# A change to a kernel

A Trainium2 kernel in Tile. Each change is traced through the code before it is run; then its result is given, and at the end why.

## The inputs

From the reference program:

~~~python
D_MODEL = 1024
BATCH = 1
SEQ = 256
DEPTH = 1
MIX_WIDTH = D_MODEL
RET_HEADS = 4
RET_DK = MIX_WIDTH // (2 * RET_HEADS)
RET_DV = MIX_WIDTH // (2 * RET_HEADS)
RET_WIDTH = RET_HEADS * RET_DV
RET_CHUNK = 128
DIFF_HEADS = 4
DIFF_DQK = MIX_WIDTH // (4 * DIFF_HEADS)
DIFF_DV = 2 * DIFF_DQK
DIFF_WIDTH = DIFF_HEADS * DIFF_DV
Q_BLOCK = 128
IN_SPLITS = [RET_HEADS * RET_DK, RET_HEADS * RET_DK, RET_WIDTH, RET_WIDTH,
             DIFF_HEADS * 2 * DIFF_DQK, DIFF_HEADS * 2 * DIFF_DQK, DIFF_WIDTH]
IN_COLS = sum(IN_SPLITS)
IN_OFFSETS = [int(o) for o in np.cumsum(IN_SPLITS)[:-1]]
PEER_HEADS = 8
PEER_TOPK = 16
N_KEYS = 128
N_EXPERTS = N_KEYS * N_KEYS
PEER_DQ = 256
PEER_TOKEN_BLOCK = 128
RMS_EPS = 1e-6
NEG_INF = -1e30
CHUNK = 64
EPS = 1e-6
A_HEADS = 8
A_DK = 128
A_DV = 128
A_QK = A_HEADS * A_DK
A_V = A_HEADS * A_DV
CONV_W = 4
CONV_CH = 2 * A_QK + A_V
B_HEADS = 8
B_DK = 128
B_DV = 128
B_K = B_HEADS * B_DK
B_V = B_HEADS * B_DV
P_HEADS = 8
P_DKEY = 256
def setup_inputs(seed=0):
    out = dict(first_inputs(seed))
    for name, value in second_inputs(seed + 1).items():
        if name != "x":
            out[name + "_2"] = value
    return out
def setup_inputs(seed=0):
    import zlib
    import numpy as np
    out = dict(_drawn_inputs(seed))
    spreads = {}
    factors = {'diff_lambda': 3.109,
     'a_onorm_2': 35.802,
     'b_lower_bound_2': 5.116,
     'b_onorm_2': 41.431,
     'final_norm_2': 22.877,
     'norm2_2': 13.837}
    for name, (base, spread) in spreads.items():
        noise = np.random.default_rng([zlib.crc32(name.encode()), seed]).standard_normal(out[name].shape)
        drawn = base * np.exp(spread * noise) if base else spread * noise
        out[name] = jnp.asarray(drawn.astype(out[name].dtype))
    for name, factor in factors.items():
        out[name] = (out[name] * factor).astype(out[name].dtype)
    return out
~~~

## The kernel

This version passes the check below. Parts that the changes do not touch are left out, as marked.

~~~python
from collections import deque
from contextlib import ExitStack, nullcontext
import numpy as np
import concourse.bass as bass
import concourse.tile as tile
from concourse import mybir
F32 = mybir.dt.float32
FR = mybir.dt.float32r
BF16 = mybir.dt.bfloat16
F16 = mybir.dt.float16
U32 = mybir.dt.uint32
I32 = mybir.dt.int32
ACTF = mybir.ActivationFunctionType
ALU = mybir.AluOpType
AX = mybir.AxisListType
PSUM = bass.MemoryType.PSUM
P = 128
T = 256
D = 1024
NC = 8
EPS = 1e-6
RAW, HI, LO = 3, 3, 3
SPLIT = 64
RET_H = 4
CONST_COLS = {}
def _constants():
# ... lines 27 to 46 left out
        lh.append(np.concatenate([mt, mt], axis=1))
# ... lines 48 to 60 left out
    al = np.zeros((P, 4, 384))
# ... lines 62 to 67 left out
    return np.ascontiguousarray(np.concatenate(cols, axis=1))
CONSTS = _constants()
class K:
    def __init__(self, tc, ins, ctx, plan):
        self.tc, self.nc, self.i = tc, tc.nc, ins
        self.fix = ctx.enter_context(tc.tile_pool(name="fix", bufs=1))
        self.ring = ctx.enter_context(tc.tile_pool(name="ring", bufs=1))
        self.ps = ctx.enter_context(tc.tile_pool(name="ps", bufs=1, space=PSUM))
        self.xh = self.fix.tile([P, NC, T], FR, name="xh")
        self.xl = self.fix.tile([P, NC, T], FR, name="xl")
        self.x = self.fix.tile([P, 2, D], F32, name="x")
        for tt in range(2):
            self.nc.sync.dma_start(out=self.x[:, tt, :], in_=ins["x"][tt])
        self.ident = self.const(self.fix, "ident")
        self.mhalf = self.fix.tile([P, 16], F32, name="mhalf")
        self.nc.vector.memset(self.mhalf, -0.5)
        self.plan = plan
        self.n_dma = self.n_cv = self.n_use = 0
# ... lines 86 to 91 stand in the diff
    def const(self, pool, name, late=False):
        a, b = CONST_COLS[name]
# ... lines 94 to 102 left out
    def bank(self, shape, dt=F32):
        tag = self.free.popleft()
        self.uid += 1
        t = self.ps.tile(shape, dt, tag=tag, name=f"b{tag}")
        return tag, t
# ... lines 108 to 112 left out
    def need(self, n):
        while len(self.free) < n:
            yield
    def done(self, tag):
        self.free.append(tag)
    def spread(self, out, name):
        self.fetch(out, self.i[name].to_broadcast([P, D]), True)
        return out
    def _dma(self):
        n = self.n_dma
        r = self.ring.tile([P, D], F32, tag="raw", name="raw", bufs=RAW)
        self.last_raw = self.nc.sync.dma_start(out=r, in_=self.plan[n]).ins
        self.raw[n] = r
        self.n_dma += 1
# ... lines 127 to 135 stand in the diff
                eng.tensor_tensor(out=l[:, a:b], in0=r[:, a:b], in1=h[:, a:b].bitcast(F32), op=ALU.subtract)
        self.hl[n] = (h, l)
        self.n_cv += 1
    def prefetch(self, ahead=2):
        end = len(self.plan)
        while self.n_cv < min(end, self.n_use + ahead):
            while self.n_dma < min(end, self.n_cv + RAW):
                self._dma()
# ... lines 144 to 149 stand in the diff
            self.prefetch(1)
        self.n_use += 1
        return self.hl.pop(n)
    def tile_ch(self, xh=None, xl=None, tag=None):
        xh, xl = (self.xh, self.xl) if xh is None else (xh, xl)
        h, l = self.weights()
        h = h.rearrange("p (c n) -> p c n", c=NC)
# ... lines 157 to 161 left out
        for c in range(NC):
            xc, yc = (xh[c], xl[c]) if isinstance(xh, list) else (xh[:, c, :], xl[:, c, :])
            for k, (a, b) in enumerate(((h, xc), (h, yc), (l, xc))):
# ... lines 165 to 170 stand in the diff
    def step(self, budget=1.5):
        self.spent -= budget
        while self.bg and self.spent < 0:
            try:
                self.spent += next(self.bg[0]) or 0.0
# ... lines 176 to 210 left out
        while not all(t in self.free for t in tags):
# ... lines 212 to 220 left out
    def acc_tile(self, tt, w, a, first, last, halves=(0, 1)):
        (h, l), (ah, al) = w, a
        ts = slice(tt * P, (tt + 1) * P)
# ... lines 224 to 238 left out
    def square(self, src, junk, acc):
        self.nc.scalar.activation(out=junk, in_=src, func=ACTF.Square, scale=D ** -0.5, accum_out=acc)
    def diagonal(self, out, r):
        self.nc.vector.tensor_scalar(out=out, in0=self.ident, scalar1=r, scalar2=None, op0=ALU.mult)
# ... lines 243 to 245 left out
    def rsqrt(self, out, m):
        return self.nc.gpsimd.tensor_tensor(out=out, in0=m, in1=self.mhalf[:, 0:1], op=ALU.pow)
    def columns(self):
        s = self.fix.tile([P, 8], F32, name="nrm", tag="nrm", bufs=2)
        return [s[:, n:n + 1] for n in range(8)]
    def transposed(self, tt, x, dr):
        nc = self.nc
# ... lines 253 to 292 stand in the diff
        x, s = self.x[:, tt, :], self.columns()
        for dh in range(2):
            hs = self.half(dh)
            self.add_half(tt, dh, None)
            self.square(x[:, hs], xn[:, hs], s[dh])
        for dh in range(2):
            hs = self.half(dh)
            nc.vector.tensor_tensor(out=xg[:, hs], in0=x[:, hs], in1=gn[:, hs], op=ALU.mult)
        nc.vector.tensor_scalar(out=s[4], in0=s[0], scalar1=s[1], scalar2=EPS, op0=ALU.add, op1=ALU.add)
        self.rsqrt(s[6], s[4])
        self.diagonal(xn[:, 0:P], s[6])
        self.transposed(tt, xg, xn[:, 0:P])
    def norm_twice(self, tt, scale, gb, gbn, xg, xgn, xn):
# ... lines 306 to 319 left out
        last = self.rsqrt(s[7], s[5])
# ... lines 321 to 330 left out
    def final(self, tt, scale, gb, xg, xn, out):
        nc = self.nc
        x, s = self.x[:, tt, :], self.columns()
        for dh in range(2):
            hs = self.half(dh)
            self.add_half(tt, dh, scale)
            self.square(x[:, hs], xn[:, hs], s[dh])
        for dh in range(2):
            hs = self.half(dh)
            nc.vector.tensor_tensor(out=xg[:, hs], in0=x[:, hs], in1=gb[:, hs], op=ALU.mult)
        nc.vector.tensor_scalar(out=s[4], in0=s[0], scalar1=s[1], scalar2=EPS, op0=ALU.add, op1=ALU.add)
        self.rsqrt(s[6], s[4])
        self.scaled(xn, xg, s[6])
        for dh in range(2):
            hs = self.half(dh)
            nc.sync.dma_start(out=out[tt][:, hs], in_=xn[:, hs])
BUD = [1.6, 1.6]
CUT = [0, 1024, 640]
# ... lines 349 to 355 stand in the diff
GS = 2.0 ** 15
def topk16(k, values, v16, i16):
# ... lines 358 to 363 left out
class Peer:
    def __init__(self, k, b, *gs):
        self.k, self.b, self.gs = k, b, gs
    def retrieve(self, tk, sc, st, it):
# ... lines 368 to 372 left out
        for tt in range(2):
# ... lines 374 to 400 left out
        for tt in range(2):
# ... lines 402 to 416 left out
            ts = slice(tt * P, (tt + 1) * P)
# ... lines 418 to 429 left out
    def gates(self):
        k, nc = self.k, self.k.nc
        pend = deque()
        for t0 in range(0, T, NB * OT):
            o1, *ow = [self.oh.tile([P, NB, P, OT], F16, name=n, tag=n, bufs=2) for n in ("o1", "ow0", "ow1")]
# ... lines 435 to 446 left out
            while len(pend) > NB * OT // TB or (pend and t0 + NB * OT >= T):
# ... lines 448 to 453 left out
                ts = slice(t1, t1 + TB)
# ... lines 455 to 473 left out
    def run(self, after):
        k, nc = self.k, self.k.nc
        b = self.b
        with ExitStack() as es:
# ... lines 478 to 486 left out
            tks = k.tc.tile_pool(name=f"tk{b}", bufs=1)
            tk = tks.__enter__()
            self.a0 = ap0.tile([P, SPLIT, T], F32, name="a0")
            nc.vector.tensor_copy(out=self.iota, in_=k.const(tk, "iota").unsqueeze(2).to_broadcast([P, P, OT]))
            skT = tk.tile([P, 16, P], F32, name="skT")
# ... lines 492 to 500 stand in the diff
                    nc.tensor.matmul(out=s[:, tt, :], lhsT=q[:, tt * P:(tt + 1) * P], rhs=skT[:, hp, :], start=True, stop=True)
                yield 0.0
                sc = tk.tile([P, 2, P], F32, name="sc", bufs=3)
                nc.scalar.activation(out=sc, in_=s, func=ACTF.Copy)
                k.done(tag)
                yield 0.0
                for tt in range(2):
                    topk16(k, sc[:, tt, :], st[:, tt, hp], it[:, tt, hp])
# ... lines 509 to 518 stand in the diff
                        k.bg.remove(gen)
                k.step(1.0)
                k.prefetch()
            k.lo_cut = CUT[1]
            k.spawn(self.retrieve(tk, None, st, it))
            closed = False
            order = list(range(SPLIT, P)) + list(range(SPLIT))
            parts = deque()
            def act_parts(n):
                e = order[n]
                a = self.a0[:, e, :] if e < SPLIT else self.a1[:, e - SPLIT, :]
                tags = ("ah", "o1") if n < P - LAST else ("ow0", "ow1")
                h, l = (self.oh.tile([P, T], FR, name=t, tag=tag, bufs=2) for t, tag in zip(("ah", "al"), tags))
                nc.scalar.activation(out=h, in_=a, func=ACTF.Copy)
                nc.vector.tensor_tensor(out=l, in0=a, in1=h.bitcast(F32), op=ALU.subtract)
                if n < P - LAST:
                    parts.append((h, l))
                return h, l
            for e in range(P):
                if not closed and not k.bg:
                    tks.__exit__(None, None, None)
                    closed = True
                    self.a1 = pool("a1").tile([P, P - SPLIT, T], F32, name="a1")
                    k.spawn(self.gates())
                assert closed or e < SPLIT
                if e == P - EARLY:
                    k.drain()
                    act_parts(0)
                self.gelu(e, k.tile_ch())
                k.step(BUD[0])
                k.prefetch()
            k.lo_cut = CUT[2]
# ... lines 551 to 557 stand in the diff
                    nc.gpsimd.tensor_tensor(out=gs[1], in0=gs[0], in1=gs[1], op=ALU.mult)
                if n + 1 < P - LAST:
                    act_parts(n + 1)
                if n == P - LAST - 4:
                    for m in range(LAST):
                        last.append(act_parts(P - LAST + m))
                a, w = parts.popleft(), k.weights()
# ... lines 565 to 580 stand in the diff
        if next(g, "end") == "end":
            k.bg.remove(g)
def transposed(k, pool, src, name, tag, bufs=1, out=None):
    yield from k.need(1)
    bt, ps = k.bank([P, 2, P])
    for tt in range(2):
        k.nc.tensor.transpose(out=ps[:, tt, :], in_=src[:, tt * P:(tt + 1) * P], identity=k.ident)
    yield
    v = out if out is not None else pool.tile([P, 2, P], F32, name=name, tag=tag, bufs=bufs)
# ... lines 590 to 598 stand in the diff
            wait()
        w, a = k.weights(), (ch[:, c, :], cl[:, c, :])
        if n < len(order) - last:
# ... lines 602 to 612 stand in the diff
    nc = k.nc
# ... lines 614 to 625 stand in the diff
        cl = pool.tile([P, 8, T], FR, name="cl")
        sg = pool.tile([P, 4, T], F32, name="sg")
        ready = set()
        def finish(c, bt, o):
# ... lines 630 to 635 left out
            on = pool.tile([P, 2, P], F32, name="on", tag="on", bufs=2)
# ... lines 637 to 645 left out
            if c < 4:
                y = pool.tile([P, T], F32, name="fy", tag="fy", bufs=2)
                nc.vector.tensor_tensor(out=y, in0=v, in1=sg[:, c, :], op=ALU.mult)
                nc.scalar.activation(out=ch[:, c, :], in_=y, func=ACTF.Copy)
                nc.vector.tensor_tensor(out=cl[:, c, :], in0=y, in1=ch[:, c, :].bitcast(F32), op=ALU.subtract)
            else:
                nc.scalar.activation(out=ch[:, c, :], in_=v, func=ACTF.Copy, scale=sub)
                nc.vector.scalar_tensor_tensor(out=cl[:, c, :], in0=v, scalar=sub, in1=ch[:, c, :].bitcast(F32),
# ... lines 654 to 661 stand in the diff
            for p in range(2):
                nc.tensor.matmul(out=s0[:, p, :], lhsT=q[:, p, 0:P], rhs=kk[:, 0:P], start=True, stop=True)
                nc.tensor.matmul(out=s1[:, p, :], lhsT=q[:, p, P:T], rhs=kk, start=True, stop=True)
# ... lines 665 to 677 left out
            for i, sc in enumerate((sc0, sc1)):
                for p in range(2):
                    nc.scalar.activation(out=sc[:, p, :], in_=sc[:, p, :], func=ACTF.Exp, bias=mx[:, 2 * i + p:2 * i + p + 1],
                                         accum_out=sm[:, i, p:p + 1])
# ... lines 682 to 694 left out
            at = pool.tile([P, 3, P], F32, name="at", tag="at", bufs=2)
# ... lines 696 to 732 left out
        for h in range(4):
            ps = k.tile_ch()
            s = pool.tile([P, T], F32, name="sig", tag="sig", bufs=2)
            sig = nc.scalar.activation(out=s, in_=ps, func=ACTF.Sigmoid).ins
            nc.vector.tensor_tensor(out=sg[:, h, :], in0=ps, in1=s, op=ALU.mult)
# ... lines 738 to 764 stand in the diff
                    if kind + n == "dq" and h == 2:
                        ret = k.const(pool, "ret", True).rearrange("p (h n) -> p h n", h=4)
                    if kind + n == "rq" and h == 0:
# ... lines 768 to 779 stand in the diff
def mix2(k):
    nc = k.nc
    with k.tc.tile_pool(name="m2", bufs=1) as pool:
        Mix2(k, pool).run()
class Mix2:
    def __init__(self, k, pool):
        self.k, self.pool, self.pin = k, pool, None
    def t(self, shape, name, dt=F32, tag=None, bufs=1):
        tag = tag or name
        return self.pool.tile(shape, dt, name=name, tag=tag, bufs=BUFS.get(tag, bufs))
# ... lines 790 to 792 left out
    def columns(self):
        k, nc, pool = self.k, self.k.nc, self.pool
        wr = k.w_ba
        wh = self.t([P, NC, 16], "bah", FR)
        wl = self.t([P, NC, 16], "bal", FR)
# ... lines 798 to 800 left out
        bt, ps = k.bank([16, T])
# ... lines 802 to 809 left out
        bt, ps = k.bank([P, 2, 16])
        for tt in range(2):
# ... lines 812 to 836 left out
        for _ in range(4):
# ... lines 838 to 846 left out
        bt, ps = k.bank([P, 3, H])
        for tt in range(2):
            nc.tensor.matmul(out=ps[:, tt, :], lhsT=self.triu, rhs=g[:, tt, :], start=True, stop=True)
        nc.tensor.matmul(out=ps[:, 2, :], lhsT=self.ones, rhs=g[:, 0, :], start=True, stop=True)
        gc = self.t([P, 2, H], "gc")
# ... lines 852 to 880 left out
        ps, done = k.tile_wide()
# ... lines 882 to 898 left out
        bt, ps = k.bank([P, 2, P])
        for tt in range(2):
# ... lines 901 to 911 left out
    def delta(self, g4):
# ... lines 913 to 935 left out
        dec = self.dec[g4]
        decc = self.t([P, 2, 4, P], "decc", tag="decc")
        for tt in range(2):
            nc.gpsimd.tensor_tensor(out=decc[:, tt], in0=dec[:, tt], in1=bc(ck[:, tt]), op=ALU.mult)
            nc.gpsimd.tensor_tensor(out=dec[:, tt], in0=dec[:, tt], in1=bc(rk[:, tt]), op=ALU.mult)
        for tt in range(2):
            nc.gpsimd.tensor_tensor(out=self.vs[:, tt, hsl], in0=self.vs[:, tt, hsl], in1=bc(irk[:, tt]), op=ALU.mult)
        nc.gpsimd.tensor_tensor(out=self.kt[:, 0, hsl], in0=self.kt[:, 0, hsl], in1=bc(kdr), op=ALU.mult)
# ... lines 944 to 956 stand in the diff
        X = self.t([P, 2, 4, P], "X")
        yield from self.blocks16(lt, X)
# ... lines 959 to 961 left out
        for lev in range(4, 7):
# ... lines 963 to 966 left out
            px = [k.bank([R, 4, P]) for tt in range(2)]
# ... lines 968 to 985 left out
            bt, ps = k.bank([P, 8, 64])
# ... lines 987 to 989 left out
            f = X.rearrange("p t h (b two s) -> p (t h b) two s", two=2, s=s)[:, :, 0, :]
            nc.vector.tensor_tensor(out=f, in0=f, in1=ps.rearrange("p h (b s) -> p (h b) s", s=s), op=ALU.subtract)
# ... lines 992 to 1003 stand in the diff
        u = self.t([P, 4, P], "u", tag="pm")
        yield from k.need(2)
        bt, ps = k.bank([P, 4, P])
        for n, h in enumerate(hs):
            nc.tensor.matmul(out=ps[:, n, :], lhsT=XT[:, 0, n, :], rhs=self.vs[:, 0, h, :], start=True, stop=True)
        bw, pw = k.bank([P, 4, P])
# ... lines 1010 to 1019 left out
        bt, ps = k.bank([P, 4, P])
# ... lines 1021 to 1029 left out
        o0, o1 = lt[:, 0], lt[:, 1]
# ... lines 1031 to 1034 left out
        bt, ps = k.bank([P, 4, P])
# ... lines 1036 to 1049 left out
        bt, ps = k.bank([P, 4, P])
# ... lines 1051 to 1056 left out
        for tt, o in enumerate((o0, o1)):
# ... lines 1058 to 1065 left out
        nc.vector.tensor_tensor(out=fq, in0=rq, in1=f.rearrange("p (a b) -> p a b", a=2), op=ALU.mult)
        for tt, o in enumerate((o0, o1)):
# ... lines 1068 to 1086 stand in the diff
        l8 = lt.rearrange("p t h n -> p (t h) n")
        x8 = X.rearrange("p t h n -> p (t h) n")
        S = self.t([P, 32, 32], "svS", tag="XT")
        nc.gpsimd.memset(S, 0.0)
        nc.gpsimd.memset(X, 0.0)
# ... lines 1092 to 1100 left out
        for b in range(2):
            bs = slice(16 * b, 16 * b + 16)
# ... lines 1103 to 1113 left out
        for b in range(2):
            bs = slice(16 * b, 16 * b + 16)
# ... lines 1116 to 1126 left out
    def hgrn(self, h):
# ... lines 1128 to 1131 left out
        kk = self.t([P, T], "hk", bufs=2)
# ... lines 1133 to 1139 left out
        bt, ps = k.bank([P, 2, P])
        for tt in range(2):
            ts = slice(tt * P, (tt + 1) * P)
# ... lines 1143 to 1147 left out
        last = lambda n: b[:, 64 * n + 63:64 * n + 64]
# ... lines 1149 to 1151 left out
        for n, (sc, bias) in enumerate(((-1.0, s01), (-1.0, last(1)), (1.0, None), (1.0, last(2)))):
            cs = slice(64 * n, 64 * n + 64)
# ... lines 1154 to 1159 left out
        bt, ps = k.bank([P, P])
# ... lines 1161 to 1165 left out
        for lev in range(6, -1, -1):
# ... lines 1167 to 1170 left out
            if lev == 6:
                for n in range(4):
                    cs = slice(64 * n, 64 * n + 64)
# ... lines 1174 to 1210 left out
        bt, o = k.bank([P, 2, P])
# ... lines 1212 to 1218 left out
        for tt in range(2):
# ... lines 1220 to 1222 left out
        on = self.t([P, 2, P], "hon", bufs=2)
# ... lines 1224 to 1228 left out
        bt, ps = k.bank([P, 2, P])
        for tt in range(2):
# ... lines 1231 to 1245 left out
        bt, pt = k.bank([P, 2, P])
        for tt in range(2):
# ... lines 1248 to 1252 left out
    def run(self):
        k, nc, pool = self.k, self.k.nc, self.pool
        self.ready = set()
        self.oah, self.oal = self.t([P, H, T], "oah", FR), self.t([P, H, T], "oal", FR)
# ... lines 1257 to 1263 left out
        self.dec = [self.t([P, 2, 4, P], f"dec{n}") for n in range(2)]
# ... lines 1265 to 1270 left out
        self.bi, self.sgb = self.t([P, 2, H, P], "bi"), self.t([P, H, T], "sgb")
        def after(n=1):
            for _ in range(n):
                pass_round(k, 10)
            k.prefetch()
        def silu(ps, out, scale=None):
            s = self.t([P, T], "ss", tag="c1")
            self.sigmoid(s, ps)
            if scale is None:
# ... lines 1280 to 1285 stand in the diff
            if kind == "c":
                self.conv(h, what)
            elif kind == "a":
# ... lines 1289 to 1304 left out
        with k.tc.issue_after(self.last_sigmoid):
            self.lnexp = k.ln_exp()
        for n in range(2):
            k.spawn(self.chain(n))
        for h in range(H):
            ps = k.tile_ch()
# ... lines 1311 to 1317 stand in the diff
        while not all(("delta", n) in self.ready for n in range(2)):
            pass_round(k, 10)
        self.ga, self.gb = ga, gb = self.t([P, H, T], "ga", tag="qc"), self.t([P, H, T], "gb", tag="kc")
        self.ob = [[self.t([P, 4, T], f"ob{a}{b}", FR, tag=t) for b, t in enumerate(tt)] for a, tt in enumerate((("X", "XT"), ("decc", "ob11")))]
        for n in range(2):
            k.spawn(self.out_chain(n))
# ... lines 1324 to 1333 left out
        self.ready.add("ya")
        while k.bg:
            pass_round(k, 10)
        mh, ml = self.t([P, H, T], "mh", FR, tag="kt"), self.t([P, H, T], "ml", FR, tag="fs")
        obh = [self.ob[c // 4][0][:, c % 4, :] for c in range(8)]
        obl = [self.ob[c // 4][1][:, c % 4, :] for c in range(8)]
# ... lines 1340 to 1346 stand in the diff
                nc.vector.tensor_tensor(out=y, in0=ps, in1=gb[:, j, :], op=ALU.mult)
# ... lines 1348 to 1370 stand in the diff
    def chain(self, n):
        for h in range(n, H, 2):
            yield from self.hgrn(h)
    def out_gate(self):
        while not all(("core", h) in self.ready for h in range(H)):
# ... lines 1376 to 1397 left out
def mix2_out_order():
    for j in range(10):
        if j < 8:
            yield "b", j
        if j > 1:
            yield "w", j - 2
# ... lines 1404 to 1410 stand in the diff
    v_order = list(range(SPLIT, P)) + list(range(SPLIT))
    plan = [i["w_in"][n] for n in range(28)] + [i["w_out"][n * P:(n + 1) * P] for n in MIX1_OUT]
    plan += [i["wq1"][n] for n in range(16)] + [i["u1"][n] for n in range(P)] + [i["v1"][:, n, :] for n in v_order]
    plan += [i["w_in_2"][n] for n in range(80)]
    plan += [i["w_branch_a_2"][n] for n in range(8)]
    for step in mix2_out_order():
        plan.append(i["w_branch_b_2"][step[1]] if step[0] == "b" else i["w_out_2"][step[1] * P:(step[1] + 1) * P])
    plan += [i["wq2"][n] for n in range(16)] + [i["u2"][n] for n in range(P)] + [i["v2"][:, n, :] for n in v_order]
    with ExitStack() as es:
        k = K(tc, ins, es, plan)
        mix1(k)
        Peer(k, 1, "final_norm_g", "norm1_2").run(k.norm_twice)
        mix2(k)
        Peer(k, 2, "final_norm_2").run(lambda *a: k.final(*a[:5], out))
# ... lines 1425 to 1453 stand in the diff
        "dt_bias_2": c(a["dt_bias_2"].reshape(1, 8)),
        "a_onorm_2": col(a["a_onorm_2"][0]),
        "b_lower_bound_2": c(a["b_lower_bound_2"].reshape(2, 8, P).transpose(2, 0, 1)),
        "b_onorm_2": col(a["b_onorm_2"][0]),
        "w_branch_a_2": _tiles(a["w_branch_a_2"][0]),
# ... lines 1459 to 1465 stand in the diff
        "final_norm_2": c(a["final_norm_2"].reshape(1, D)),
    }
def kernel(**inputs):
    import concourse.bacc as bacc
    from concourse.bass_utils import run_bass_kernel_spmd
    nc = bacc.Bacc("TRN2", target_bir_lowering=False, num_devices=1)
    arrays = {f"in_{n}_dram": v for n, v in _layout(inputs).items()}
    ins = {n[3:-5]: nc.dram_tensor(n, v.shape, mybir.dt.from_np(v.dtype), kind="ExternalInput").ap() for n, v in arrays.items()}
# ... lines 1474 to 1478 left out
~~~

## The check

Each version is built for the chip and then run in the instruction-level simulator with its race detector on. The run must end, and the outputs must be finite and agree with the reference within bounds. A version can fail by a data race, a semaphore race, a deadlock, NaN or inf, wrong values, a read of memory that it has not written, or a refusal by the build. The simulator fills memory that was never written with NaN and refuses most reads of bytes that still belong to an earlier tile. Tile gives a tile its slot at its first write; tiles of one tag take their slots in the order in which the code first writes them, while other ready work may be reordered; a deadlock over slots is found when the kernel is built.

## Change 1, to the kernel above

~~~diff
--- before.py
+++ after.py
@@ -86,6 +86,7 @@
         self.raw, self.hl = {}, {}
         self.free = deque(["y0", "y1", "y2", "y3", "g0", "g1"])
         self.lo_cut = D
+        self.place = {}
         self.uid = 0
         self.bg, self.later, self.spent = [], [], 0.0
         self.g = self.load(self.fix, "norm_mix_g", [NC])
@@ -127,9 +128,11 @@
     def _conv(self):
         n = self.n_cv
         r = self.raw.pop(n)
-        h = self.ring.tile([P, D], FR, tag="hi", name="hi", bufs=HI)
+        if n in self.place:
+            h, l = self.place.pop(n)
+        else:
+            h, l = (self.ring.tile([P, D], FR, tag=t, name=t, bufs=b) for t, b in (("hi", HI), ("lo", LO)))
         self.nc.scalar.activation(out=h, in_=r, func=ACTF.Copy)
-        l = self.ring.tile([P, D], FR, tag="lo", name="lo", bufs=LO)
         m = self.lo_cut
         for eng, a, b in ((self.nc.vector, 0, m), (self.nc.gpsimd, m, D)):
             if b > a:
@@ -144,6 +147,10 @@
             self._conv()
         while self.n_dma < min(end, self.n_cv + RAW):
             self._dma()
+    def hold(self, n, homes):
+        for m, pair in enumerate(homes):
+            assert self.n_use + n + m >= self.n_cv
+            self.place[self.n_use + n + m] = pair
     def weights(self):
         n = self.n_use
         if n not in self.hl:
@@ -165,6 +172,29 @@
                 self.nc.tensor.matmul(out=ps, lhsT=a[:, c, :], rhs=b,
                                       start=(c == 0 and k == 0), stop=(c == NC - 1 and k == 2))
         return ps
+    def tile_tok(self, tt, w, n, y):
+        h, l = w
+        ts = slice(tt * P, (tt + 1) * P)
+        todo = [(x, b, c2) for x, bs in ((self.xh, (h, l)), (self.xl, (h,))) for c2 in range(2) for b in bs]
+        for m, (x, b, c2) in enumerate(todo):
+            self.nc.tensor.matmul(out=y, lhsT=x[:, 2 * n + c2, ts], rhs=b[:, c2 * 512:c2 * 512 + 512],
+                                  start=(n == 0 and m == 0), stop=(n == 3 and m == len(todo) - 1))
+    def seam(self, norms):
+        self.prefetch(3)
+        norms[0]()
+        ws = [self.weights() for _ in range(3)]
+        self.quads = [self.bank([P, 512])]
+        for n in range(3):
+            self.tile_tok(0, ws[n], n, self.quads[0][1])
+        norms[1]()
+        self.quads.append(self.bank([P, 512]))
+        for n in range(3):
+            self.tile_tok(1, ws[n], n, self.quads[1][1])
+            with self.tc.issue_after(self.last_act):
+                self.prefetch(n + 1)
+        w = self.weights()
+        for tt in range(2):
+            self.tile_tok(tt, w, 3, self.quads[tt][1])
     def spawn(self, gen):
         self.bg.append(gen)
         return gen
@@ -253,40 +283,39 @@
         ts = slice(tt * P, (tt + 1) * P)
         for c4 in range(2):
             tag, ps = self.bank([P, 4, P])
-            cs = slice(c4 * 4, c4 * 4 + 4)
             for c in range(4):
                 cc = c4 * 4 + c
                 nc.tensor.matmul(out=ps[:, c, :], lhsT=x[:, cc * P:(cc + 1) * P], rhs=dr, start=True, stop=True)
-            h = self.xh[:, cs, ts]
-            last = nc.scalar.activation(out=h, in_=ps, func=ACTF.Copy)
-            nc.vector.tensor_tensor(out=self.xl[:, cs, ts], in0=ps, in1=h.bitcast(F32), op=ALU.subtract)
+            for c in range(0, 4, 2):
+                cs = slice(c4 * 4 + c, c4 * 4 + c + 2)
+                h, v = self.xh[:, cs, ts], ps[:, c:c + 2]
+                last = nc.scalar.activation(out=h, in_=v, func=ACTF.Copy)
+                nc.vector.tensor_tensor(out=self.xl[:, cs, ts], in0=v, in1=h.bitcast(F32), op=ALU.subtract)
             self.done(tag)
         self.last_act = last.ins
-    def prefetch_behind(self, ahead=3):
-        with self.tc.issue_after(self.last_act):
-            self.prefetch(ahead)
-    def norm_first(self, g, xn):
+    def norm_first(self, tt, g, xn):
         nc = self.nc
-        banks = [self.bank([P, 2, 2, P]) for c2 in range(4)]
-        for tt in range(2):
-            x, s = self.x[:, tt, :], self.columns()
-            self.square(x[:, 512:D], xn[tt][:, 512:D], s[0])
-            nc.vector.scalar_tensor_tensor(out=xn[tt][:, 0:512], in0=x[:, 0:512], scalar=1.0 / D, in1=x[:, 0:512],
-                                           op0=ALU.mult, op1=ALU.mult, accum_out=s[1])
-            nc.vector.tensor_scalar(out=s[4], in0=s[0], scalar1=s[1], scalar2=EPS, op0=ALU.add, op1=ALU.add)
-            self.rsqrt(s[6], s[4])
-            dr = xn[tt][:, 0:P]
-            self.diagonal(dr, s[6])
-            for c in range(NC):
-                nc.tensor.matmul(out=banks[c // 2][1][:, c % 2, tt, :], lhsT=x[:, c * P:(c + 1) * P], rhs=dr, start=True, stop=True)
-        for c in range(NC):
-            tag, ps = banks[c // 2]
-            v, h = ps[:, c % 2].rearrange("p a b -> p (a b)"), self.xh[:, c, :]
-            last = nc.scalar.activation(out=h, in_=v, func=ACTF.Copy, scale=g[:, c:c + 1])
-            nc.vector.scalar_tensor_tensor(out=self.xl[:, c, :], in0=v, scalar=g[:, c:c + 1], in1=h.bitcast(F32),
-                                           op0=ALU.mult, op1=ALU.subtract)
-            if c % 2:
-                self.done(tag)
+        x, s = self.x[:, tt, :], self.columns()
+        self.square(x[:, 512:D], xn[:, 512:D], s[0])
+        nc.vector.scalar_tensor_tensor(out=xn[:, 0:512], in0=x[:, 0:512], scalar=1.0 / D, in1=x[:, 0:512],
+                                       op0=ALU.mult, op1=ALU.mult, accum_out=s[1])
+        nc.vector.tensor_scalar(out=s[4], in0=s[0], scalar1=s[1], scalar2=EPS, op0=ALU.add, op1=ALU.add)
+        self.rsqrt(s[6], s[4])
+        dr = xn[:, 0:P]
+        self.diagonal(dr, s[6])
+        ts = slice(tt * P, (tt + 1) * P)
+        for c4 in range(2):
+            tag, ps = self.bank([P, 4, P])
+            for c in range(4):
+                cc = c4 * 4 + c
+                nc.tensor.matmul(out=ps[:, c, :], lhsT=x[:, cc * P:(cc + 1) * P], rhs=dr, start=True, stop=True)
+            for c in range(4):
+                cc = c4 * 4 + c
+                h, gc = self.xh[:, cc, ts], g[:, cc:cc + 1]
+                last = nc.scalar.activation(out=h, in_=ps[:, c, :], func=ACTF.Copy, scale=gc)
+                nc.vector.scalar_tensor_tensor(out=self.xl[:, cc, ts], in0=ps[:, c, :], scalar=gc, in1=h.bitcast(F32),
+                                               op0=ALU.mult, op1=ALU.subtract)
+            self.done(tag)
         self.last_act = last.ins
     def norm(self, tt, gn, xg, xn):
         nc = self.nc
@@ -349,7 +378,7 @@
 TB = 4
 OT = 2
 NB = 8 // OT
-LAST = 2
+LAST = 3
 EARLY = 1
 HB = 4
 AB = 2
@@ -492,9 +521,21 @@
             nc.scalar.dma_start(out=skT, in_=k.i[f"sk{b}"])
             st = tk.tile([P, 2, 16, 16], F32, name="st")
             it = tk.tile([P, 2, 16, 16], U32, name="it")
-            def search(hp, ps):
-                q = tk.tile([P, T], F32, name="q", bufs=2)
-                nc.scalar.activation(out=q, in_=ps, func=ACTF.Copy)
+            qt = tk.tile([P, 2, 512], F32, name="qt")
+            for tt, (tag, ps) in enumerate(k.quads):
+                nc.scalar.activation(out=qt[:, tt], in_=ps, func=ACTF.Copy)
+                k.done(tag)
+            def search(hp, ps=None):
+                q = tk.tile([P, T], F32, name="q", bufs=3)
+                if ps is None:
+                    tag, ps = k.bank([P, T])
+                    for tt in range(2):
+                        nc.tensor.transpose(out=ps[:, tt * P:(tt + 1) * P], in_=qt[:, tt, hp * P:(hp + 1) * P], identity=k.ident)
+                    yield 0.0
+                    nc.scalar.activation(out=q, in_=ps, func=ACTF.Copy)
+                    k.done(tag)
+                else:
+                    nc.scalar.activation(out=q, in_=ps, func=ACTF.Copy)
                 yield 0.0
                 tag, s = k.bank([P, 2, P])
                 for tt in range(2):
@@ -509,10 +550,10 @@
                     yield 1.2
             k.prefetch()
             k.lo_cut = CUT[0]
-            for hp in range(16):
+            for hp in range(4, 16):
                 ps = k.tile_ch()
-                for gen in k.bg[:3]:
-                    pass
+                if hp % 3 == 1:
+                    k.spawn(search(hp // 3 - 1))
                 k.spawn(search(hp, ps))
                 for gen in list(k.bg):
                     if next(gen, "end") == "end":
@@ -551,7 +592,10 @@
             k.acc_begin(lambda: k.step(0.1))
             row = lambda n: self.a1[:, 4 * n:4 * n + 4, :].rearrange("p a b -> p (a b)")
             last = []
+            flat = lambda n: row(n).bitcast(FR)
             for n in range(P - LAST):
+                if n == P - 16:
+                    k.hold(16 - LAST, [(flat(8 + 2 * m), flat(9 + 2 * m)) for m in range(LAST)])
                 if n == 40:
                     gs = [k.spread(row(m), g) for m, g in enumerate(self.gs)]
                 if n == 60 and len(gs) > 1:
@@ -565,16 +609,18 @@
                 for tt in range(2):
                     k.acc_tile(tt, w, a, n == 0, False)
                 k.step(BUD[1])
-                k.prefetch()
+                k.prefetch(2 + max(0, (n - (P - LAST - 9)) // 2))
             held = [(k.weights(), a) for a in last]
             i = k.acc_held(0, held)
-            k.prefetch(1)
+            k.prefetch(3)
             with k.tc.issue_after(i):
                 k.acc_held(1, held)
-            for tt in range(2):
-                after(tt, 1.0 / GS, *gs, *(row(len(gs) + 3 * tt + m) for m in range(3)))
+            norms = [lambda tt=tt: after(tt, 1.0 / GS, *gs, *(row(len(gs) + 3 * tt + m) for m in range(3))) for tt in range(2)]
             if k.n_use < len(k.plan):
-                k.prefetch_behind()
+                k.seam(norms)
+            else:
+                for f in norms:
+                    f()
 CUT1 = 640
 def pass_round(k, n):
     for g in list(k.bg[:n]):
@@ -590,9 +636,11 @@
     k.nc.scalar.activation(out=v, in_=ps, func=ACTF.Copy)
     k.done(bt)
     return v
-def out_proj(k, order, ch, cl, ready, last=2):
+def out_proj(k, order, ch, cl, ready, homes):
     wait = lambda: pass_round(k, 4)
+    last = len(homes)
     k.acc_begin(wait)
+    k.hold(len(order) - last, homes)
     ws = []
     for n, c in enumerate(order):
         while c not in ready:
@@ -602,11 +650,11 @@
             for tt in range(2):
                 k.acc_tile(tt, w, a, n == 0, False)
             wait()
-            k.prefetch()
+            k.prefetch(min(3 + n, last + 3))
         else:
             ws.append((w, a))
     i = k.acc_held(0, ws)
-    k.prefetch(1)
+    k.prefetch(3)
     with k.tc.issue_after(i):
         k.acc_held(1, ws)
 def mix1(k):
@@ -614,12 +662,15 @@
     k.lo_cut = CUT1
     k.prefetch(1)
     with k.tc.tile_pool(name="m1", bufs=1) as pool:
-        k.norm_first(k.g, [pool.tile([P, D], F32, name="xn", tag="xn", bufs=2) for tt in range(2)])
-        k.prefetch_behind()
+        k.seam([lambda tt=tt: k.norm_first(tt, k.g, pool.tile([P, D], F32, name="xn", tag="xn", bufs=2)) for tt in range(2)])
+        vt = pool.tile([P, 2, 4, P], F32, name="vt")
+        for tt, (tag, ps) in enumerate(k.quads):
+            nc.scalar.activation(out=vt[:, tt].rearrange("p h n -> p (h n)"), in_=ps, func=ACTF.Copy)
+            k.done(tag)
+        k.prefetch()
         half = k.const(pool, "half", True)
         sub = pool.tile([P, 1], F32, name="sub")
         k.fetch(sub, k.i["diff_subln_g"], True)
-        nc.vector.tensor_scalar(out=sub, in0=sub, scalar1=1.0 - (0.8 - 0.6), scalar2=None, op0=ALU.mult)
         dl = pool.tile([P, 4, 64], F32, name="dl")
         k.fetch(dl, k.i["diff_lambda"].to_broadcast([P, 256]).rearrange("p (a b) -> p a b", a=4), True)
         ch = pool.tile([P, 8, T], FR, name="ch")
@@ -654,8 +705,8 @@
                                                op0=ALU.mult, op1=ALU.subtract)
             k.done(bt)
             ready.add(c)
-        def diff(h, q, kk, vch):
-            v = yield from transposed(k, pool, vch, "dv", "v", 2)
+        def diff(h, q, kk):
+            v = vt[:, :, h, :]
             yield from k.need(2)
             b0, s0 = k.bank([P, 2, P])
             b1, s1 = k.bank([P, 2, T])
@@ -738,27 +789,32 @@
             if h == 0:
                 alibi = k.const(pool, "alibi", True).rearrange("p (h n) -> p h n", h=4)
             k.prefetch()
-        pr = pool.tile([P, 2, 64], F32, name="pr")
-        d2 = dl.rearrange("p (a two) b -> p a two b", two=2)
-        nc.vector.tensor_tensor(out=pr, in0=d2[:, :, 0, :], in1=d2[:, :, 1, :], op=ALU.mult)
         lam = pool.tile([P, 3], F32, name="lam")
-        nc.vector.tensor_reduce(out=lam[:, 0:2], in_=pr, axis=AX.X, op=ALU.add)
-        with k.tc.issue_after(sig):
-            nc.scalar.activation(out=lam[:, 0:2], in_=lam[:, 0:2], func=ACTF.Exp)
         mlam = lam[:, 2:3]
-        def lam_last():
+        def lambdas():
+            yield
+            yield
+            yield
+            pr = pool.tile([P, 2, 64], F32, name="pr")
+            d2 = dl.rearrange("p (a two) b -> p a two b", two=2)
+            nc.vector.tensor_tensor(out=pr, in0=d2[:, :, 0, :], in1=d2[:, :, 1, :], op=ALU.mult)
+            nc.vector.tensor_reduce(out=lam[:, 0:2], in_=pr, axis=AX.X, op=ALU.add)
+            with k.tc.issue_after(sig):
+                nc.scalar.activation(out=lam[:, 0:2], in_=lam[:, 0:2], func=ACTF.Exp)
+            nc.vector.tensor_scalar(out=sub, in0=sub, scalar1=1.0 - (0.8 - 0.6), scalar2=None, op0=ALU.mult)
             yield
             yield
             nc.vector.tensor_tensor(out=lam[:, 2:3], in0=lam[:, 1:2], in1=lam[:, 0:1], op=ALU.subtract)
             nc.vector.tensor_scalar(out=lam[:, 2:3], in0=lam[:, 2:3], scalar1=0.8 - 0.6, scalar2=None, op0=ALU.subtract)
-        k.spawn(lam_last())
+        k.spawn(lambdas())
         for kind, work in (("d", diff), ("r", retain)):
             for h in range(4):
                 got = []
-                for n in "qkv":
+                parts = "qk" if kind == "d" else "qkv"
+                for n in parts:
                     ps = k.tile_ch()
                     got.append(halves(ps) if kind + n == "dq" else taken(ps, kind + n))
-                    if n == "v":
+                    if n == parts[-1]:
                         k.spawn(work(h, *got))
                     pass_round(k, 4)
                     pass_round(k, 4)
@@ -768,12 +824,10 @@
                         k.load_mix2()
                     k.prefetch()
         gn = k.spread(pool.tile([P, D], F32, name="gn"), "norm_ffn_g")
-        out_proj(k, MIX1_OUT, ch, cl, ready)
-        for tt in range(2):
-            k.norm(tt, gn, *(pool.tile([P, D], F32, name=n, tag=n, bufs=2) for n in ("xg", "xn")))
-        k.prefetch_behind()
+        out_proj(k, MIX1_OUT, ch, cl, ready, [[pool.tile([P, D], FR, name=f"w{a}{b}") for b in range(2)] for a in range(LAST)])
+        k.seam([lambda tt=tt: k.norm(tt, gn, *(pool.tile([P, D], F32, name=n, tag=n, bufs=2) for n in ("xg", "xn"))) for tt in range(2)])
 MIX1_OUT = [4, 5, 6, 7, 0, 1, 2, 3]
-MIX1_TILES = [12, 13, 14, 15] + [b + h for h in range(4) for b in (16, 20, 24)] + [b + h for h in range(4) for b in (0, 4, 8)]
+MIX1_TILES = [12, 13, 14, 15] + [b + h for h in range(4) for b in (16, 20)] + [b + h for h in range(4) for b in (0, 4, 8)]
 H = 8
 CUT2 = [640, 640]
 BUFS = {"c0": 3, "c1": 3, "c2": 2}
@@ -944,13 +998,14 @@
         nc.gpsimd.tensor_tensor(out=self.kt[:, 1, hsl], in0=self.kt[:, 1, hsl], in1=bc(self.eg[:, hsl]), op=ALU.mult)
         yield
         for other, d in ((self.kc, decc), (self.qc, dec)):
-            for tt in range(2):
+            yield from k.need(2)
+            banks = [k.bank([P, 4, P]) for tt in range(2)]
+            for tt, (bt, ps) in enumerate(banks):
                 ts = slice(tt * P, (tt + 1) * P)
-                yield from k.need(1)
-                bt, ps = k.bank([P, 4, P])
                 for n, h in enumerate(hs):
                     nc.tensor.matmul(out=ps[:, n, :], lhsT=self.kc[:, h, ts], rhs=other[:, h, ts], start=True, stop=True)
-                yield
+            yield
+            for tt, (bt, ps) in enumerate(banks):
                 nc.vector.tensor_tensor(out=d[:, tt], in0=ps, in1=d[:, tt], op=ALU.mult)
                 k.done(bt)
         lt, aqk = decc, dec
@@ -992,12 +1047,13 @@
             k.done(bt)
             yield
         XT = self.t([P, 2, 4, P], "XT")
-        for tt in range(2):
-            yield from k.need(1)
-            bt, px = k.bank([P, 4, P])
+        yield from k.need(2)
+        banks = [k.bank([P, 4, P]) for tt in range(2)]
+        for tt, (bt, px) in enumerate(banks):
             for h in range(4):
                 nc.tensor.transpose(out=px[:, h, :], in_=X[:, tt, h, :], identity=k.ident)
-            yield
+        yield
+        for tt, (bt, px) in enumerate(banks):
             nc.scalar.activation(out=XT[:, tt], in_=px, func=ACTF.Copy)
             k.done(bt)
         yield
@@ -1068,19 +1124,20 @@
             nc.vector.tensor_tensor(out=o, in0=o, in1=bc(fq[:, tt]), op=ALU.mult)
         while "a_gate" not in self.ready:
             yield
-        for tt, o in enumerate((o0, o1)):
-            ts = slice(tt * P, (tt + 1) * P)
-            yield from k.need(1)
-            bt, ps = k.bank([P, 4, P])
+        yield from k.need(2)
+        banks = [k.bank([P, 4, P]) for tt in range(2)]
+        for (bt, ps), o in zip(banks, (o0, o1)):
             for n in range(4):
                 nc.tensor.transpose(out=ps[:, n, :], in_=o[:, n, :], identity=k.ident)
-            yield
+        yield
+        for tt, (bt, ps) in enumerate(banks):
+            ts = slice(tt * P, (tt + 1) * P)
             y = self.t([P, 4, P], "oy", tag="pm2")
             nc.vector.tensor_tensor(out=y, in0=ps, in1=self.sga[:, hsl, ts], op=ALU.mult)
             k.done(bt)
             nc.scalar.activation(out=self.oah[:, hsl, ts], in_=y, func=ACTF.Copy)
             nc.gpsimd.tensor_tensor(out=self.oal[:, hsl, ts], in0=y, in1=self.oah[:, hsl, ts].bitcast(F32), op=ALU.subtract)
-            yield
+        yield
         self.ready.add(("delta", g4))
     def blocks16(self, lt, X):
         nc = self.k.nc
@@ -1280,6 +1337,10 @@
                 nc.vector.tensor_tensor(out=out, in0=ps, in1=s, op=ALU.mult)
             else:
                 nc.vector.scalar_tensor_tensor(out=out, in0=ps, scalar=scale, in1=s, op0=ALU.mult, op1=ALU.mult)
+        for tt, (tag, ps) in enumerate(k.quads):
+            nc.scalar.activation(out=self.bi[:, tt, 0:4, :].rearrange("p h n -> p (h n)"), in_=ps, func=ACTF.Copy)
+            k.done(tag)
+        self.ready.update(("b_i", h) for h in range(4))
         k.lo_cut = CUT2[0]
         next(k.spawn(self.columns()))
         for kind, h, what in mix2_in_order():
@@ -1311,7 +1372,7 @@
             nc.scalar.activation(out=self.sgb[:, h, :], in_=ps, func=ACTF.Copy)
             after(2)
         k.spawn(self.out_gate())
-        for h in range(H):
+        for h in range(4, H):
             ps = k.tile_ch()
             k.spawn(self.token_value(h, ps))
             after(2)
@@ -1340,7 +1401,10 @@
         k.acc_begin(None)
         gn = k.spread(self.t([P, D], "gn", tag="ax"), "norm2_2")
         held = []
-        for what, j in mix2_out_order():
+        cut = lambda t: [t[:, 4 * n:4 * n + 4, :].rearrange("p a b -> p (a b)") for n in range(2)]
+        k.hold(16 - LAST, [cut(self.oah), cut(self.oal), [self.t([P, D], f"wd{n}", FR, tag=f"dec{n}") for n in range(2)]])
+        for n, (what, j) in enumerate(mix2_out_order()):
+            ahead = 2 + min(LAST + 1, max(0, (n - 4) // 2))
             if what == "b":
                 ps = k.tile_ch(obh, obl)
                 y = self.t([P, T], "by", tag="c0")
@@ -1348,23 +1412,21 @@
                 nc.vector.tensor_tensor(out=y, in0=y, in1=mx[:, j, :], op=ALU.add)
                 nc.scalar.activation(out=mh[:, j, :], in_=y, func=ACTF.Copy)
                 nc.vector.tensor_tensor(out=ml[:, j, :], in0=y, in1=mh[:, j, :].bitcast(F32), op=ALU.subtract)
-                k.prefetch()
+                k.prefetch(ahead)
                 continue
             w, a = k.weights(), (mh[:, j, :], ml[:, j, :])
-            if j < 6:
+            if j < 8 - LAST:
                 for tt in range(2):
                     k.acc_tile(tt, w, a, j == 0, False)
-                k.prefetch()
+                k.prefetch(ahead)
             else:
                 held.append((w, a))
         i = k.acc_held(0, held)
-        k.prefetch(1)
+        k.prefetch(3)
         with k.tc.issue_after(i):
             k.acc_held(1, held)
         xg, xn = self.t([P, 2, D], "xg", tag="bi"), self.t([P, 2, D], "xn", tag="sgb")
-        for tt in range(2):
-            k.norm(tt, gn, xg[:, tt], xn[:, tt])
-        k.prefetch_behind()
+        k.seam([lambda tt=tt: k.norm(tt, gn, xg[:, tt], xn[:, tt]) for tt in range(2)])
     def both(self):
         yield from self.delta(0)
         yield from self.delta(1)
@@ -1404,7 +1466,7 @@
 _A = 3072 + 16
 _PART = lambda b: [_A + b * 1024 + h * 128 for h in range(8)]
 MIX2_COLS = ([w * 1024 + h * 128 if kind == "c" else _PART("af".index(kind))[h] for kind, h, w in mix2_in_order()]
-             + _PART(3) + _PART(4) + _PART(2) + _PART(5) + _PART(6))
+             + _PART(3) + _PART(4) + _PART(2)[4:] + _PART(5) + _PART(6))
 def program(tc, ins, out):
     nc = tc.nc
     i = ins
@@ -1425,29 +1487,32 @@
 def _tiles(w):
     n = w.shape[1] // P
     return np.ascontiguousarray(w.reshape(NC, P, n, P).transpose(2, 1, 0, 3)).reshape(n, P, D)
+def _quads(w):
+    return np.ascontiguousarray(w.reshape(4, 2, P, 512).transpose(0, 2, 1, 3)).reshape(4, P, D)
 def _layout(a):
     a = {n: np.asarray(v) for n, v in a.items()}
     c = np.ascontiguousarray
     col = lambda g: c(g.reshape(-1, P).T)
     table = lambda u: c(u.reshape(P, P, NC, P).transpose(1, 3, 2, 0)).reshape(P, P, D)
     picked = lambda w, cols: np.concatenate([w[:, n:n + P] for n in cols], axis=1)
+    queries = lambda w: np.concatenate([_quads(w[:, 0:512]), _tiles(w[:, 512:])])
     w2 = a["w_in_2"][0]
     return {
         "x": a["x"].reshape(2, P, D),
         "consts": CONSTS,
         "norm_mix_g": col(a["norm_mix_g"][0]),
-        "w_in": _tiles(picked(a["w_in"][0], [n * P for n in MIX1_TILES])),
+        "w_in": np.concatenate([_quads(a["w_in"][0][:, 24 * P:28 * P]), _tiles(picked(a["w_in"][0], [n * P for n in MIX1_TILES]))]),
         "diff_lambda": c(a["diff_lambda"].reshape(1, 256)),
         "diff_subln_g": col(a["diff_subln_g"][0]),
         "w_out": c(a["w_out"][0]),
         "norm_ffn_g": c(a["norm_ffn_g"].reshape(1, D)),
-        "wq1": _tiles(a["peer_wq"][0]),
+        "wq1": queries(a["peer_wq"][0]),
         "sk1": c(a["peer_subkeys"][0].transpose(3, 0, 1, 2)).reshape(P, 16, P),
         "u1": table(a["peer_u"][0]),
         "v1": c(a["peer_v"][0]).reshape(P, P, D),
         "final_norm_g": c(a["final_norm_g"].reshape(1, D)),
         "norm1_2": c(a["norm1_2"].reshape(1, D)),
-        "w_in_2": _tiles(picked(w2, MIX2_COLS)),
+        "w_in_2": np.concatenate([_quads(w2[:, _PART(2)[0]:_PART(2)[4]]), _tiles(picked(w2, MIX2_COLS))]),
         "w_ba": c(w2[:, 3072:3088].reshape(NC, P, 16).transpose(1, 0, 2)),
         "conv_a_2": c(a["conv_a_2"][0].reshape(4, 24, P).transpose(2, 1, 0)),
         "a_log_2": c(a["a_log_2"].reshape(1, 8)),
@@ -1459,7 +1524,7 @@
         "w_branch_b_2": _tiles(a["w_branch_b_2"][0]),
         "w_out_2": c(a["w_out_2"][0]),
         "norm2_2": c(a["norm2_2"].reshape(1, D)),
-        "wq2": _tiles(a["w_pq_2"][0]),
+        "wq2": queries(a["w_pq_2"][0]),
         "sk2": c(a["sub_keys_2"][0].transpose(3, 1, 0, 2)).reshape(P, 16, P),
         "u2": table(a["expert_u_2"][0]),
         "v2": c(a["expert_v_2"][0]).reshape(P, P, D),
~~~

### Trace

1. Hunks in order.
- `K.__init__`, `_conv`, `hold`: a dict `place` sends the hi/lo of chosen plan indices to given buffers instead of ring tags `hi`/`lo` (3 slots each).
- `tile_tok`, `seam`: token-major product of four 512-column weights into two banks `quads`.
- `transposed`, `norm_first`: split by `tt`, two banks in turn, finer evacuation.
- `LAST` 2 to 3.
- Peer search: `qt`, `q` bufs 3, transposes for hp 0..3; loop from hp 4.
- Peer accumulation: `hold` at n=112 into `a1` rows 8..13, deeper prefetch, `seam`.
- `out_proj`: `homes`, deeper prefetch.
- `mix1`: `vt`, `lambdas`, fewer tiles, six tiles `w{a}{b}`.
- `delta`: pairs of banks taken together.
- `Mix2.run`: `bi` from `quads`, token values from head 4, `hold`, split at `8 - LAST`.
- `_quads`, plan layouts.

2. Weight layout. `_quads` reshapes to (4,2,128,512) and transposes to (4,128,2,512), so tile n holds rows (2n+c2)*128+p. `tile_tok` reads `x[:, 2 * n + c2, ts]` against `b[:, c2 * 512:...]`, which matches. `todo` has 6 entries: xh with h and l, and xl with h, for c2 0 and 1. Start is only at n=0, m=0 and stop at n=3, m=5. One bank holds [128,512] fp32 = 2048 bytes and one group. PE operands are FR in SBUF, output in PSUM: legal.

3. Do plan counts still agree? w_in: 4 quads + 4 + 8 + 12 = 28, as `range(28)`. Columns 24P:28P are the last of seven 512-wide splits, the diff values, and `v = vt[:, :, h, :]` reads them token-major. wq: 4 + 12 = 16. w_in_2 drops `_PART(2)[:4]` (four tiles) and adds four quads, so 80 stays. Counts hold.

4. Search loop. hp=4 spawns search(0), hp=7 search(1), hp=10 search(2), hp=13 search(3), hence all of 0..3 once. `qt` is written by both copies before any search. PE transposes of F32 `qt` go to a [P,T] bank. Closed.

5. `hold` in the Peer. At n=112, before `weights()`, n_use is v112; 16-3=13 gives v125, v126, v127. The previous prefetch was 2 ahead, so n_cv is at most v114 and the assertion holds. Rows 8..13 of `a1` are entries 32..55, which `order` consumes at n=32..55. `gs` takes rows 0,1, and the norms rows 2..7 (or 1..6). No overlap.

6. Does the deeper prefetch exceed the ring? At n=120 the argument is 2+(120-116)//2 = 4, and n_use is v121, so v121..v124 are all ring tiles against 3 slots. v124's hi needs v121's slot. v121's matmuls read v121 and parts already traced by `act_parts(121)`; neither depends on v124's conversion. The scheduler can place those matmuls first, so there is a delay and no cycle. At n=124 the argument is 6: v125..v127 go to homes and three tiles to the ring, which fits.

7. `out_proj`: eight weights, last=3, hold(5). n=3: prefetch 6 from index 4 gives 4, 8, 9 in the ring and 5..7 in homes. n=4: 8, 9, 10. Fits. The homes are six tiles of 4 KiB, named apart; as with `pool.tile(..., name="gn")`, no tag is given. The m1 total cannot be formed from the printed lines.

8. `Mix2` order: b0, b1, then (b2,w0) ... (b7,w5) at 2..13, w6 at 14, w7 at 15. hold(13) covers w5, w6, w7, and `j < 8 - LAST` holds j=5,6,7. Agreement. The homes `oah`/`oal` slices are 4*256 = 1024 wide; `wd0`/`wd1` reuse tags dec0/dec1 after the deltas.

9. `lambdas`: `sub` is scaled after three yields; the generator is spawned ahead of all diff work, whose `finish` comes much later. `lam` is complete two yields on. Likely closed; the exact reader steps are partly left out.

10. Other users of `LAST`. In the Peer the held activation halves are made at n = P-LAST-4 = 121:
`for m in range(LAST): last.append(act_parts(P - LAST + m))`.
`act_parts` is unchanged: `tags = ("ah", "o1") if n < P - LAST else ("ow0", "ow1")`, then `self.oh.tile([P, T], FR, name=t, tag=tag, bufs=2)`. For n=125, 126, 127 the h tiles all take tag ow0 and the l tiles all take ow1, two slots each. Before, LAST=2 made exactly two. Question: can the third get a slot?

11. Slots by hand. n=125 takes ow0 slot A and ow1 slot A; n=126 takes B and B (after `gates` has let them go). n=127 must wait until 125's h and l are released. A release depends on every accessor. The later accessors of 125's pair are the matmuls in `k.acc_held(0, held)` and in `k.acc_held(1, held)`, since `held = [(k.weights(), a) for a in last]` gives all three pairs to both calls. Weights got homes in this change; activations got none.

12. Can `acc_held(1, ...)` read pair 125 before pair 127 is written? It stands inside `with k.tc.issue_after(i)`, so each of its PE instructions is placed behind `i`, returned by `acc_held(0, held)`. The body of `acc_held` is left out. If `i` is a closing matmul of token half 0, or of one bank of it, it reads pair 127. Then the chain is: write 127 waits for the release of 125; the release waits for `acc_held(1)`; that waits for `i`; `i` waits for the write of 127. This is a cycle over slots. Only an `i` placed before the first use of 127 would avoid it, and the ordering of half 1 behind half 0 suggests the end of a chain.

13. Correction to a possible escape: n=127's first write cannot take a slot of another tag. ow0 slots are 2048 bytes and the tile 1024 bytes, but two tiles do not share one slot. Reordering of other work does not help, because the blocked writes are themselves the inputs.

14. Remaining: `delta` takes two banks at once behind `need(2)`, and frees both after one yield; nothing is awaited while holding them. `seam` takes one quad bank, then `norms[1]` takes banks one at a time and frees each. No shortage is visible among the six tags, though the `acc` release is left out.

15. Weighing: layouts, counts, and homes agree. The fault is `LAST = 3` against `bufs=2` on ow0/ow1, where three pairs must live through both `acc_held` calls. It is schedule-independent once `i` closes half 0, and would be found while the kernel is built, before any value is computed. The forecast is a deadlock over tile slots.

Verdict before the run: it deadlocks (chance of passing: 8 in 100).

### Result

The version deadlocked.

~~~text
DeadlockException: Deadlock detected!
Tile ah_10696 (needed by I-10698, InstActivation from kernel.py::573) is waiting for a slot of tag 'ow0' of pool 'oh1' (bufs=2); all of that tag's slots are held by ah_10688, ah_10692.
Tile raw_10931 (needed by I-10932, InstDMACopy from kernel.py::125) is waiting for a slot of tag 'raw' (without tag= or offset=, a tile's tag is its name) of pool 'ring' (bufs=3); all of that tag's slots are held by raw_10764, raw_10783, raw_10790.
If the tiles on a line above must be live at the same time, raise bufs= for their tag or give some of them another tag.
  line 1540, in kernel: with tile.TileContext(nc, schedule_with_timeline_sim=True) as tc:
~~~

## Trying a fix

Steps 10 to 12 found this. `ah_10696` is the `h` of n=127, while `ah_10688` and `ah_10692` are those of 125 and 126. `raw_10931` is likely a consequence: its `raw` slots wait on conversions that need the seam's matmuls. The repair must house three pairs; 2048-byte slots each fit one.

~~~diff
--- before.py
+++ after.py
@@ -569,6 +569,9 @@
                 e = order[n]
                 a = self.a0[:, e, :] if e < SPLIT else self.a1[:, e - SPLIT, :]
-                tags = ("ah", "o1") if n < P - LAST else ("ow0", "ow1")
-                h, l = (self.oh.tile([P, T], FR, name=t, tag=tag, bufs=2) for t, tag in zip(("ah", "al"), tags))
+                if n < P - LAST:
+                    h, l = (self.oh.tile([P, T], FR, name=t, tag=tag, bufs=2) for t, tag in (("ah", "ah"), ("al", "o1")))
+                else:
+                    pair = self.oh.tile([P, 2, T], FR, name="ap", tag=f"ow{n % 2}", bufs=2)
+                    h, l = pair[:, 0, :], pair[:, 1, :]
                 nc.scalar.activation(out=h, in_=a, func=ACTF.Copy)
                 nc.vector.tensor_tensor(out=l, in0=a, in1=h.bitcast(F32), op=ALU.subtract)
~~~

Each late pair becomes one tile of 2 * 256 * 4 = 2048 bytes, exactly a slot of `ow0` or `ow1`. Pairs 125 and 127 take the two slots of `ow1`, and 126 takes one of `ow0`, so all three live together without more space. The two halves are disjoint, and slices are already used as activation operands in `out_proj`. The remaining risk is a fault hidden behind this one in the first seam after the Peer or in `Mix2`, whose homes and left-out lines are unproved. Chance of passing: 80 in 100.

The patched version was refused by the build.

~~~text
DOES NOT COMPILE: [INTERNAL_ERROR] [NCC_INLA001] Unhandled exception with message: === BIR verification failed ===
Reason: Instruction output is consumed by FP32r matmult I-10789 but is not rounded to FP32r
Instruction: I-4187
Opcode: Activation
Instruction Source: (Activation: I-4187)Source Kernel "kernel:"File "kernel.py",line 489
Output index: 0
Argument AP:
Access Pattern: [[16384,128],[256,64],[1,4]]
Offset: 0
Memory Location: {a1_4039}@SB<0,162400>(128x65536)#Internal DebugInfo: <a1_4039||[128, 64, 256]>
[cut]
~~~

### A second try, on top of the first

The slot deadlock is gone, so the first patch held; a fault it hid now shows. The message (it is cut) says that the FP32r matmul I-10789 consumes output of I-4187, an activation not rounded to FP32r. Its pattern, 64 entries of stride 256 by 4 columns in `a1_4039`, is likely the gates' store of `TB` = 4 tokens into the F32 tile `a1`. Change 1's `flat = lambda n: row(n).bitcast(FR)` puts weight homes inside that tile, so the refused location has an unrounded writer, although the homes overwrite it. A repair can supply homes that are FR tiles. Other printed homes are. Separate tiles fit once `a1` is dead: its last reader is `act_parts(63)`, traced at n=62. The rows for gains and norms lie in the same bytes, so they must move too.

~~~diff
--- before.py
+++ after.py
@@ -583,5 +583,6 @@
                     tks.__exit__(None, None, None)
                     closed = True
-                    self.a1 = pool("a1").tile([P, P - SPLIT, T], F32, name="a1")
+                    a1s = ExitStack()
+                    self.a1 = a1s.enter_context(k.tc.tile_pool(name=f"a1{b}", bufs=1)).tile([P, P - SPLIT, T], F32, name="a1")
                     k.spawn(self.gates())
                 assert closed or e < SPLIT
@@ -594,13 +595,15 @@
             k.lo_cut = CUT[2]
             k.acc_begin(lambda: k.step(0.1))
-            row = lambda n: self.a1[:, 4 * n:4 * n + 4, :].rearrange("p a b -> p (a b)")
+            row = lambda n, dt=F32: rp.tile([P, D], dt, name=f"row{n}")[:, :]
             last = []
-            flat = lambda n: row(n).bitcast(FR)
+            flat = lambda n: row(n, FR)
             for n in range(P - LAST):
                 if n == P - 16:
                     k.hold(16 - LAST, [(flat(8 + 2 * m), flat(9 + 2 * m)) for m in range(LAST)])
-                if n == 40:
+                if n == SPLIT:
+                    a1s.close()
+                    rp = pool("rows")
                     gs = [k.spread(row(m), g) for m, g in enumerate(self.gs)]
-                if n == 60 and len(gs) > 1:
+                if n == SPLIT + 20 and len(gs) > 1:
                     nc.gpsimd.tensor_tensor(out=gs[1], in0=gs[0], in1=gs[1], op=ALU.mult)
                 if n + 1 < P - LAST:
~~~

The homes become FR tiles written only by the conversions, so the consumed location has no unrounded writer. At most 2 + 6 + 6 = 14 rows of 4096 bytes need 56 KiB, inside the 64 KiB that `a1` leaves, and the pool swap repeats the order that `tks` shows. Gains now load at n=64 and multiply at n=84, well before the norms. The risks are the left-out `pool` helper, the order in which pools close, and a later fault in `Mix2` or in the race check. Chance of passing: 72 in 100.

The patched version passed the check.

The run confirms that no slot cycle, build refusal or checked fault remains; it ran in the simulator, not on a chip. The second try called the gates' store only likely, but the refusal names line 489. By the diff's numbering (line 349 before is 378 after) that is line 460 of the first version, inside the left-out lines of `gates`; the store itself is not printed. That the left-out `pool` helper suits the rows was a guess, which the run bears out. The first patch removes the slot cycle, and the second meets the verifier's rule. By the printed lines `_conv` had already written the homes whole and rounded, so the second patch changes no value that the matmuls read. The three held pairs and the homes stay. It orders every gain and norm row and home behind all uses of `a1`, and loads the gains at n=64 instead of 40. No run tested a hunk of the second patch alone.

## Why change 1 failed

Two rules decide the case. Tiles of one tag share `bufs` slots, as the first message states, and a tile keeps its slot until its last accessor. Before the change `LAST = 2` made exactly two late pairs, so two slots per tag were enough even with both `acc_held` calls reading them all.

The second rule comes from the build's refusal: an activation's output that an FP32r matmul consumes must be written rounded to FP32r. The message applies it to an earlier writer of `a1` whose pattern also touches the bytes of the homes. So `bitcast(FR)` on those rows does not satisfy it while that unrounded writer is there, even though rounded halves overwrite the old values before the matmul. Before the change the weights lay in `hi` and `lo` tiles declared `FR`, and `a1` held no weights. The deadlock hid this, since it stopped the build earlier.

On a chip. The build stops while the instructions are being ordered, so no program exists and nothing reaches a chip.

The trace in hindsight. Steps 10 to 12 decided the first fault. Step 13 holds as well: two tiles do not share a slot. The patched version puts both halves of a pair into one tile.

Step 5 holds on bytes and order, but it asked only about overlap. It did not ask what type the tile under the homes had, and step 15's "layouts, counts, and homes agree" passed over the second fault.

Step 6 holds in "v124's hi needs v121's slot": v121 to v124 are four tiles on three slots. Its "At n=124 the argument is 6" is right too: 2 + (124-116)//2.

Step 12 rested on the left-out body of `acc_held`; the message supports a cycle but does not print what `i` is. Steps 7, 9 and 14 left the m1 space total, the readers of `sub` and `lam`, and the release of the `acc` banks open. The patched version does not touch those lines and passes, which bears them out in the simulator.

To carry over. When a constant that sets how many items are held to the end is raised, list every tile each item keeps live and compare the new count with `bufs` of its tag, not only for the operand that the change gave new homes. For a new home, check also the type its tile was declared with and who else writes it, not only whether its bytes are free.
